# A change to a kernel

A Trainium2 kernel in Tile. Each change is traced through the code before it is run; then its result is given, and at the end why.

## The inputs

From the reference program:

~~~python
D_MODEL = 1024
BATCH = 1
SEQ = 2048
DEPTH = 1
N_MIXERS = 3
HEAD_DIM = 64
N_HEADS = D_MODEL // HEAD_DIM
REL_BUCKETS = 32
REL_MAX_DIST = 2048
Q_BLOCK = 128
LN_EPS = 1e-5
GLA_HEADS = 4
GLA_DK = D_MODEL // 2 // GLA_HEADS
GLA_DV = D_MODEL // GLA_HEADS
GLA_GATE_RANK = 16
GLA_TAU = 16.0
GLA_CHUNK = 64
GLA_IN = 2 * GLA_HEADS * GLA_DK + 2 * GLA_HEADS * GLA_DV + GLA_GATE_RANK
NSA_KV_GROUPS = 4
NSA_Q_PER_KV = N_HEADS // NSA_KV_GROUPS
CMP_LEN = 32
CMP_STRIDE = 16
CMP_HIDDEN = 256
SEL_LEN = 64
SEL_TOP = 16
WIN_LEN = 512
NSA_IN = N_HEADS * HEAD_DIM + 6 * NSA_KV_GROUPS * HEAD_DIM + 3 * N_HEADS
DIL_GROUPS = ((128, 1), (512, 4), (2048, 16))
DIL_IN = len(DIL_GROUPS) * 3 * N_HEADS * HEAD_DIM
D_FF = 2816
CONV_W = 3
DN_ALPHA = (2 * DEPTH) ** 0.25
DN_BETA = (8 * DEPTH) ** -0.25
kernel_name = "hybrid_gla_nsa_dilated_deepnorm"
_drawn_inputs = setup_inputs
def setup_inputs(seed: int = 0) -> dict:
    key = jax.random.key(seed)
    keys = iter(jax.random.split(key, 32))
    def nrm(shape, std):
        return std * jax.random.normal(next(keys), shape, jnp.float32)
    n_a, n_b, n_c = (len(range(m, DEPTH, N_MIXERS)) for m in range(N_MIXERS))
    D = D_MODEL
    hd = N_HEADS * HEAD_DIM
    return {
        'x': nrm((BATCH, SEQ, D), 1.0),
        'c': nrm((BATCH, D), 1.0),
        'rel_table': nrm((REL_BUCKETS, N_HEADS), 0.5),
        'mod_w': nrm((DEPTH, 2, D, 3 * D), 0.5 * D ** -0.5),
        'mod_b': nrm((DEPTH, 2, 3 * D), 0.02),
        'ln_g': 1.0 + nrm((DEPTH, 2, D), 0.02),
        'ln_b': nrm((DEPTH, 2, D), 0.02),
        'gla_w_in': nrm((n_a, D, GLA_IN), D ** -0.5),
        'gla_w_a2': nrm((n_a, GLA_GATE_RANK, GLA_HEADS * GLA_DK), GLA_GATE_RANK ** -0.5),
        'gla_b_a': nrm((n_a, GLA_HEADS * GLA_DK), 0.1),
        'gla_norm_g': 1.0 + nrm((n_a, GLA_DV), 0.02),
        'gla_w_o': nrm((n_a, GLA_HEADS * GLA_DV, D), DN_BETA * (GLA_HEADS * GLA_DV) ** -0.5),
        'nsa_w_in': nrm((n_b, D, NSA_IN), D ** -0.5),
        'nsa_cmp_pe': nrm((n_b, 2, CMP_LEN, HEAD_DIM), 0.1),
        'nsa_cmp_w1': nrm((n_b, 2, CMP_LEN * HEAD_DIM, CMP_HIDDEN), (CMP_LEN * HEAD_DIM) ** -0.5),
        'nsa_cmp_b1': nrm((n_b, 2, CMP_HIDDEN), 0.02),
        'nsa_cmp_w2': nrm((n_b, 2, CMP_HIDDEN, HEAD_DIM), CMP_HIDDEN ** -0.5),
        'nsa_w_o': nrm((n_b, hd, D), DN_BETA * hd ** -0.5),
        'dil_w_in': nrm((n_c, D, DIL_IN), D ** -0.5),
        'dil_w_o': nrm((n_c, hd, D), DN_BETA * hd ** -0.5),
        'ffn_w_up': nrm((DEPTH, D, 2 * D_FF), D ** -0.5),
        'ffn_conv_w': nrm((DEPTH, CONV_W, D_FF), CONV_W ** -0.5),
        'ffn_conv_b': nrm((DEPTH, D_FF), 0.02),
        'ffn_w_down': nrm((DEPTH, D_FF, D), DN_BETA * D_FF ** -0.5),
    }
def setup_inputs(seed=0):
    import zlib
    import numpy as np
    out = dict(_drawn_inputs(seed))
    spreads = {}
    factors = {'gla_b_a': 3.161, 'gla_norm_g': 21.464, 'ffn_conv_b': 8.0}
    for name, (base, spread) in spreads.items():
        noise = np.random.default_rng([zlib.crc32(name.encode()), seed]).standard_normal(out[name].shape)
        drawn = base * np.exp(spread * noise) if base else spread * noise
        out[name] = __import__('jax').numpy.asarray(drawn.astype(out[name].dtype))
    for name, factor in factors.items():
        out[name] = (out[name] * factor).astype(out[name].dtype)
    return out
~~~

## The kernel

This version passes the check below. Parts that the changes do not touch are left out, as marked.

~~~python
from contextlib import ExitStack
import concourse.bass as bass
import concourse.tile as tile
from concourse import mybir
from concourse.masks import make_identity
from concourse._compat import with_exitstack
F32 = mybir.dt.float32
F32R = mybir.dt.float32r
U32 = mybir.dt.uint32
AF = mybir.ActivationFunctionType
ALU = mybir.AluOpType
PSUM = bass.MemoryType.PSUM
DRAM = bass.MemoryType.DRAM
P = 128
D = 1024
S = 2048
KT = D // P
NH = 4
DV = 256
TB = 512
NTB = S // TB
CH = 64
DFF = 2816
NJ = DFF // P
# ... lines 25 to 55 left out
):
    nc = tc.nc
    load = nc.sync.dma_start
    store = nc.sync.dma_start
# ... lines 60 to 62 left out
    hlp = ctx.enter_context(tc.tile_pool(name="hlp", bufs=4))
    t2p = ctx.enter_context(tc.tile_pool(name="t2p", bufs=5))
    zp = ctx.enter_context(tc.tile_pool(name="zp", bufs=4))
    ps = ctx.enter_context(tc.tile_pool(name="ps", bufs=1, space=PSUM))
    dram = ctx.enter_context(tc.tile_pool(name="dram", bufs=1, space=DRAM))
# ... lines 68 to 73 left out
    def psum(tag, bufs=1):
        return ps.tile([P, 512], F32, tag=tag, name="ps_" + tag, bufs=bufs)
    def raw_tile(name="raw"):
        return rawp.tile([P, 1024], F32, tag="raw", name=name)
    def z_tile(name="z"):
        return zp.tile([P, 1024], F32, tag="z", name=name)
# ... lines 80 to 87 left out
        return hlp.tile([P, 2, 1024], F32R, tag=tag, name="hl", bufs=2 if tag == "h2" else 1)
    def split(h, l, src, lsrc=None):
# ... lines 90 to 92 left out
        return nc.vector.tensor_tensor(l, src if lsrc is None else lsrc, h.bitcast(F32), op=ALU.subtract)
# ... lines 94 to 97 left out
    stream = []
# ... lines 99 to 105 left out
    def load_unit():
        src = stream[len(stream_loads)][0]
        raw = src() if callable(src) else raw_tile()
        dst = raw if callable(src) or len(src.shape) == 2 else raw.rearrange("p (n x) -> p n x", n=4)
        gate = stream[len(stream_loads)][3]
        stream_loads.append(None if callable(src) else load(dst, src))
        if gate is not None:
            rv = raw.rearrange("p (k c) -> p k c", k=2)
            nc.vector.tensor_tensor(rv, rv, gate()[:, None, :].to_broadcast([P, 2, 512]), op=ALU.mult)
        loaded.append(raw)
    def issue(n):
        while len(issued) < min(n, len(stream), stop[0]):
            src, keep_in, kept, _ = stream[len(issued)]
            if kept is not None:
                hl = hl_tile()
                stream_loads.append(load(hl.bitcast(F32), kept))
                issued.append(hl)
                continue
            if not loaded:
                load_unit()
            raw = loaded.pop(0)
            hl = hl_tile()
            accs["hl"] = split(hl[:, 0], hl[:, 1], raw)
            if keep_in is not None:
                store(keep_in, hl.bitcast(F32))
            issued.append(hl)
# ... lines 132 to 157 left out
    nc.gpsimd.affine_select(out=maskf, in_=maskf, pattern=[[1, P]], compare_op=ALU.is_ge, fill=0.0,
                            base=0, channel_multiplier=-1)
# ... lines 160 to 184 left out
    qk_d = [[dram.tile([P, 1024], F32, name=f"qk_d{t}_{h}") for h in range(NH)] for t in range(NTB)]
    e_d = [[dram.tile([P, 1024], F32, name=f"e_d{t}_{h}") for h in range(NH)] for t in range(NTB)]
# ... lines 187 to 189 left out
    def mod_load(t, s, pr, q):
        src = mws[s, 2 * pr:2 * pr + 2, q // 2, :, q % 2 * 512:q % 2 * 512 + 512]
# ... lines 192 to 242 left out
    def gate_end(s, gs):
        mb = raw_tile("graw")
        load(mb, mbg[s:s + 1].partition_broadcast(P))
        for hf in range(2):
# ... lines 247 to 250 left out
    X_AT = ((0, 0), (1, 0), (1, 1), (0, 1))
    def x_raw(hf, n, pr, r):
        half, b = X_AT[n]
        load(r, xm2_d[2 * hf + b][2 * half + pr].rearrange("p k t -> p (k t)"))
    def x_pre(hf, pr):
        b11, b21, b22, b12 = [(raw_tile if hf == 0 else z_tile)("xp") for _ in range(4)]
# ... lines 257 to 270 left out
    def x_stage(up, hf, i):
        raws = []
        for pr in range(2):
            if hf == 0 and i in PROD[:4]:
                r = u_tile(up, "xs")[:, 0:1024]
            else:
                r = z_tile("xs")
# ... lines 278 to 286 left out
    def x_fill(pool, X, i, raws, tiles=()):
        X[i] = []
        for pr in range(2):
            t = tiles[pr] if tiles else x_tile(pool, i)
            split(t[:, 0], t[:, 1], raws[pr])
            for k in range(2):
                X[i].append((t[:, 0, k * 512:k * 512 + 512], t[:, 1, k * 512:k * 512 + 512]))
    def add(eng, o, a, b, op=ALU.add):
        return eng.tensor_tensor(o, a, b, op=op)
    SUB = ALU.subtract
    lo, hi = slice(0, 512), slice(512, 1024)
    def w_load(hf, j):
        wu, wg = raw_tile("wu"), raw_tile("wg")
        load(wu, wup[2 * j])
        load(wg, wup[2 * j + 1])
        return dict(hf=hf, j=j, wu=wu, wg=wg, d2=wh_d[j], d3=ws_d[j])
    def w_sums1(W):
        if W["hf"] == 0:
            W["s3"] = t2p.tile([P, 512], F32, tag="t2", name="s3")
            add(nc.vector, W["s3"], W["wu"][:, lo], W["wg"][:, lo], SUB)
        add(nc.vector, W["wg"][:, lo], W["wg"][:, lo], W["wg"][:, hi])
    def w_h0(W):
        W["h0"] = hl_tile("h0")
        split(W["h0"][:, 0], W["h0"][:, 1], W["wu"])
    def w_sums2(W):
        if W["hf"] == 0:
            add(nc.vector, W["wu"][:, lo], W["wg"][:, lo], W["wu"][:, lo], SUB)
            add(nc.vector, W["wu"][:, hi], W["wu"][:, hi], W["wu"][:, lo], SUB)
    def w_h2(W):
        W["h2"] = hl_tile("h2")
        if W["hf"] == 0:
            split(W["h2"][:, 0], W["h2"][:, 1], W["wu"])
            if W["d2"] is not None:
                store(W["d2"], W["h2"].bitcast(F32))
        else:
            load(W["h2"].bitcast(F32), W["d2"])
    steps = {}
    pos = [0]
    def at_unit(u, fn, *a):
        steps.setdefault(u, []).append((fn, a))
    def run_to(p):
        while steps:
# ... lines 329 to 331 left out
            for fn, a in steps.pop(u):
# ... lines 333 to 344 left out
    def w_h3(W):
        W["h3"] = h3_pool[0].tile([P, 2, 512], F32R, tag="h3", name="h3")
        if W["hf"] == 0:
            split(W["h3"][:, 0], W["h3"][:, 1], W["s3"])
            if W["d3"] is not None:
                store(W["d3"], W["h3"].bitcast(F32))
        else:
            load(W["h3"].bitcast(F32), W["d3"])
    def w_h1(W):
        W["h1"] = hl_tile("h1")
        split(W["h1"][:, 0], W["h1"][:, 1], W["wg"])
    WHERE = (("h0", 0), ("h0", 1), ("h2", 1), ("h1", 1), ("h1", 0), ("h2", 0), ("h3", 0))
    def w_parts(W, i):
        h, half = WHERE[i]
        t = W[h]
        return [(t[:, 0, half * 512 + k * P:half * 512 + k * P + P],
                 t[:, 1, half * 512 + k * P:half * 512 + k * P + P]) for k in range(4)]
# ... lines 362 to 366 left out
    def keep(po, name):
        t = t2p.tile([P, 512], F32, tag="t2", name=name)
        with tc.high_priority(offset=300):
            return t, nc.scalar.copy(t, po)
# ... lines 371 to 373 left out
    if True:
# ... lines 375 to 382 left out
        made = set()
        xrow = x.rearrange("(t p) d -> t p d", p=P)
# ... lines 385 to 391 left out
        def heads2(hp):
            return wab[12 * hp + 4:12 * hp + 8].rearrange("n p (u x) -> u p n x", u=4)
        for src in (wab[16], wab[17], *[heads2(0)[u] for u in range(4)], wab[18], wab[19]):
            stream.append((src, None, None, None))
        RAW = {0: 0, 1: 2, 3: 6}
        vraw = {}
        for hf in range(2):
            for i in PROD:
                for u in range(2):
                    src = wab[12 * ((RAW[i] + u) // 4) + (RAW[i] + u) % 4] if i in RAW else wvc_d[i][u]
# ... lines 402 to 408 stand in the diff
            two = [xbp.tile([P, 2, 1024], F32, tag="xb", name="mraw", bufs=6) for q in range(2)]
            w = [two[q // 2][:, q % 2] for q in range(4)]
            for q in range(4):
                mod_load(w[q], 0, pr, q)
            if pr == 0:
                load_unit()
                load_unit()
            xr = z_tile("xraw")
# ... lines 417 to 421 left out
        load_unit()
        start_loads(1)
        def spin(n, pm, after=None):
            for _ in range(n):
# ... lines 426 to 430 left out
        def at_decays(u, tb, heads):
            at_unit(u - 2, a3_load, tb)
            at_unit(u, decays, tb, heads)
# ... lines 434 to 441 left out
        mod_cols(0, 0, range(4), start[0][0], [dk for dk in range(KT) if dk not in dict(PE_ROWS)], seq=seq)
# ... lines 443 to 458 left out
        def make_waw():
            wv = waw.rearrange("p k (r c) -> p k r c", r=3)
            wb = war[:, :, None, :].to_broadcast([P, KT, 3, 16])
            cast = nc.scalar.copy(wv[:, :, :, 0:16], wb)
# ... lines 463 to 467 left out
        def make_w2s():
            w2r = t2p.tile([96, 512], F32, tag="t2", name="w2r")
            load(w2r, wa2)
            order(nc.scalar.copy(w2s, w2r), accs["last"])
# ... lines 472 to 480 left out
        a3, edir = {}, {}
        def a3_load(tb):
            assert ("a", tb) in made
            a3[tb] = t2p.tile([P, TB], F32R, tag="t2", name="A3")[0:96]
            load(a3[tb].bitcast(F32), a3_d[tb])
        def decays(tb, heads):
# ... lines 487 to 491 left out
            assert ("a", tb) in made
            A3 = a3.pop(tb)
            for h in heads:
# ... lines 495 to 497 left out
                az = t2p.tile([P, TB], F32, tag="t2", name="az")
                mn = t2p.tile([P, TB], F32, tag="t2", name="mn")
                nc.scalar.activation(mn, lg, AF.Identity, bias=bah)
                i0 = nc.scalar.activation(az, mn, AF.Abs)
                if h == heads[0]:
                    order(ld, i0)
                order(nc.scalar.activation(az, az, AF.Exp, scale=-1.0), ld)
# ... lines 505 to 520 stand in the diff
                nc.tensor.matmul(pa[0:96], w[:, kt], xs[kt][0], start=first and kt == kts[0], stop=False)
                nc.tensor.matmul(pa[0:96], w[:, kt], xs[kt][1], start=False, stop=last and kt == kts[-1])
        def evac_a(pa, tb):
            A3 = t2p.tile([96, TB], F32R, tag="t2", name="A3")
            nc.scalar.copy(A3, pa[0:96])
            nc.vector.tensor_tensor(A3[32:64], pa[32:64], A3[32:64].bitcast(F32), op=ALU.subtract)
            store(a3_d[tb], A3.bitcast(F32))
            made.add(("a", tb))
        def keep_a(pa, hf):
            t = t2p.tile([96, TB], F32, tag="t2", name="ak")
            nc.scalar.copy(t, pa[0:96])
            store(ak_d[hf], t)
            made.add(("ak", hf))
            return t
        def ak_back(hf):
            assert ("ak", hf) in made
# ... lines 537 to 542 left out
        def gate_rows(tb, X):
            w = accs.pop("waw")
            pa = psum("w", 4)
            if tb == 2:
                mm_a(pa, w, X[0], range(4))
                ak = keep_a(pa, 1)
                pa = psum("w", 4)
                mm_a(pa, w, [None] * 4 + X[1], range(4, KT))
            else:
                ak = ak_back(tb // 2)
                mm_a(pa, w, X[4] + X[2], range(KT))
            add(nc.vector, ak, ak, pa[0:96])
            evac_a(ak, tb)
        def x_put(X, i, pr, raw, t=None):
            if t is None:
                t = xp_tile(i)
            if X[i] is None:
                X[i] = [None] * 4
            split(t[:, 0], t[:, 1], raw)
            for k in range(2):
                X[i][2 * pr + k] = t[:, 0, k * 512:k * 512 + 512], t[:, 1, k * 512:k * 512 + 512]
# ... lines 564 to 587 left out
        def qk_out(tb, h, pq, pk):
            t = raw_tile("qk")
            nc.scalar.copy(t[:, 0:512], pq)
            nc.scalar.copy(t[:, 512:1024], pk)
            store(qk_d[tb][h], t)
            made.add(("qk", tb, h))
        X = [None] * 7
        x1 = []
        def gemm_start():
            banks = [psum("mm", 4) for _ in range(4)]
            pq, pk, pa = psum("w", 4), psum("w", 4), psum("w", 4)
# ... lines 599 to 601 left out
            def make(pr):
# ... lines 603 to 610 left out
                for k in range(2):
# ... lines 612 to 615 left out
                    hi = nc.scalar.activation(t[:, 0, sl], r, AF.Identity, bias=b, scale=a)
# ... lines 617 to 619 left out
                    else:
                        rr = r
                        hi = nc.scalar.activation(r, r, AF.Identity, bias=b, scale=a)
# ... lines 623 to 626 left out
                for th, tl, rr in los:
                    lo = nc.vector.tensor_tensor(tl, rr, th.bitcast(F32), op=ALU.subtract)
                    if pr < 2:
                        seq(lo)
                return hi, lo
# ... lines 632 to 634 left out
            hi, lo = make(0)
            mod_row1(0, 1, start[1][0], hi)
            mod_cols(0, 1, range(4), start[1][0], range(1, 2), seq)
            accs["last"] = lo
            issue(3)
            order(accs["copy"], hi)
# ... lines 641 to 643 left out
            hi = next(decay_w)
            next(decay_w, None)
            for pr in range(4):
                if pr < 3:
                    load_unit()
                    if pr < 2:
                        start_loads(pr + 2)
                        mod_row1(0, pr + 2, start[pr + 2][0], hi)
# ... lines 652 to 655 left out
                if pr == 3:
                    load_unit()
                    load_unit()
# ... lines 659 to 676 left out
                if pr < 3:
                    hi, lo = make(pr + 1)
                    accs["last"] = lo
                mm_a(pa, waw, xm, kts, pr in (0, 2), pr in (1, 3))
                if pr == 1:
                    keep_a(pa, 0)
                if pr == 2:
                    make_w2s()
                if pr < 3:
                    issue(4 + pr)
# ... lines 687 to 690 left out
            X[0], X[1] = xm[0:4], xm[4:8]
            issue(6 + AHEAD)
            ak = ak_back(0)
            add(nc.vector, ak, ak, pa[0:96])
# ... lines 695 to 709 left out
        def v_raw(q):
            two = [xbp.tile([P, 2, 1024], F32, tag="xb", name="vraw", bufs=6) for _ in range(2)]
            vraw[q] = [t[:, k] for t in two for k in range(2)]
            for n, r in enumerate(vraw[q]):
                load(r, wab[12 * (n // 2) + (2 * n + q) % 4])
        def v_sums(q):
# ... lines 716 to 718 left out
            issue(8 + q + 1)
# ... lines 720 to 727 left out
        def t_first(pr):
            b11, b21, b12, b22 = tok(pr)
            add(nc.vector, b11, b12, b11, SUB)
            x_put(X, 4, pr, b11)
            add(nc.vector, b11, b22, b11, SUB)
            x_put(X, 5, pr, b11)
        def t_6(pr):
            b11, b21, b12, b22 = tok(pr)
            add(nc.vector, b12, b22, b12, SUB)
            x_put(X, 6, pr, b12)
        def t_3(pr):
            b11, b21, b12, b22 = tok(pr)
            add(nc.vector, b21, b21, b11, SUB)
            x_put(X, 3, pr, b21)
        def t_2(pr):
            x_put(X, 2, pr, tok(pr)[3])
        def v_out(tb, t, c, src):
            store(v_d[tb][t][c], src)
        def v_group(hf, X):
            A = [psum("mm", 4) for _ in range(4)]
            C = p1 = u2 = u3 = None
            def ev_half(name):
                two = [ev_tile(name) for _ in range(2)]
                return [two[t // 2][:, t % 2 * 512:t % 2 * 512 + 512] for t in range(4)]
            for i in PROD:
                if i in (1, 4):
                    C = [psum("w", 4) for _ in range(4)]
                bank = C if i in (1, 4, 2) else A
                fresh = i in (0, 1, 4)
                for u in range(2):
                    w = unit()
                    wv = w.rearrange("p s (k c) -> p s k c", k=2)
                    for t in range(4):
                        tk = slice(t * P, t * P + P)
                        for k in range(2):
                            xh, xl = X[i][2 * u + k]
# ... lines 764 to 768 left out
                if i == 0:
                    p1 = [t2p.tile([P, 512], F32, tag="t2", name="p1") for _ in range(4)]
                elif i == 5:
                    u2 = ev_half("u2")
                elif i == 6:
                    u3 = ev_half("u3")
                for t in range(4):
                    if i in (0, 5, 6):
                        dst = {0: p1, 5: u2, 6: u3}[i][t]
                        with tc.high_priority(offset=300):
                            nc.scalar.copy(dst, A[t])
# ... lines 780 to 785 left out
                    if i == 3:
                        vt = t2p.tile([P, 512], F32, tag="t2", name="vt")
                        with tc.high_priority(offset=300):
                            nc.scalar.copy(vt, A[t])
                        v_out(tb, t, 1, vt)
                    if i == 2:
# ... lines 792 to 801 stand in the diff
            done_x(p, 3)
        def r_up(p, after=None):
# ... lines 804 to 809 stand in the diff
            else:
                a = nc.scalar.activation(p["r0"][:, 512:1024], p["pa"], AF.Silu)
                nc.scalar.activation(p["r0"][:, 0:512], p["r0"][:, 0:512], AF.Silu)
# ... lines 813 to 826 stand in the diff
            raws = []
            assert ("xp", 0) in made and ("xp", 1) in made
            for pr in range(2):
                r = z_tile("xs")
                half_k, b = X_AT[i] if i < 4 else (0, 0)
                load(r, xm1_d[2 + b][2 * half_k + pr] if i < 3 else xt1_d[i][pr])
# ... lines 833 to 835 left out
        def done_x(p, i):
            if p["refill"] is not None:
                for pr, r in enumerate(staged.pop(0)):
                    x_put(p["refill"], i, pr, r)
                if nexts:
                    x_stage1(nexts.pop(0))
        def r_iter(W, Wn, prev, X, refill):
            p = dict(W=W, X=X, refill=refill)
            def prod(i, po, first):
                mmk(po, w_parts(W, i), X[i], first)
                done_x(p, i)
            pa = p["pa"] = psum("mm", 4)
            prod(0, pa, True)
            p1, _ = keep(pa, "p1")
            if Wn is not None:
                w_sums1(Wn)
            if prev is not None:
                r_gate(prev)
            w_h1(W)
            tick()
            pb = psum("mm", 4)
            prod(1, pb, True)
            p["r0"] = ev_tile("r0")
            add(nc.vector, p["r0"][:, 0:512], pb, p1)
            if Wn is not None:
                w_h0(Wn)
            tick()
            prod(5, pa, False)
            p["u2"], u2i = keep(pa, "u2")
            if Wn is not None:
                w_sums2(Wn)
            if prev is not None:
                r_up(prev, u2i)
            if Wn is not None:
                w_h2(Wn)
            tick()
            pc = p["pc"] = psum("w", 4)
            prod(4, pc, True)
            tick()
            prod(6, pa, False)
            u3, u3i = keep(pa, "u3")
            accs["u3"] = u3i
            p["r1"] = ev_tile("r1")
            add(nc.vector, p["r1"][:, 512:1024], pc, u3)
            if prev is not None:
                r_end(prev, u3i)
            if Wn is not None:
                w_h3(Wn)
            tick()
            return p
        rw = {}
        def r_first(hf):
            rw["W"] = r_load(hf, 0)
        def r_first1():
            w_sums1(rw["W"])
            w_h0(rw["W"])
        def r_first2():
            w_sums2(rw["W"])
            w_h2(rw["W"])
# ... lines 895 to 907 stand in the diff
            r_gate(prev)
            r_up(prev)
            r_end(prev)
        def x_prep(pr):
            b11, b12, b21, b22 = [z_tile("xp") for _ in range(4)]
            for r, tb, p in ((b11, 2, pr), (b12, 3, pr), (b22, 3, pr + 2), (b21, 2, pr + 2)):
# ... lines 914 to 924 left out
            store(xt1_d[3][pr], b21)
            made.add(("xp", pr))
        gs1 = {}
        def mods(q):
            if q >= 8 and q % 4 not in held[q // 4]:
                held[q // 4][q % 4] = z_tile("mraw")
# ... lines 931 to 937 stand in the diff
        stop[0] = NS["v0"]
        gemm_start()
        T_AT = (0, 1, 2, 3, 4, 5, 6, 8, 9)
        for u, f, pr in zip(T_AT, (t_first, v_sums2, t_6, t_6, v_sums2, t_3, t_3, t_2, t_2), (1, 0, 0, 1, 1, 0, 1, 0, 1)):
            at_unit(V0 + u, f, pr)
        R_AT = ((8, 11, 12), (43, 45, 46))
        for hf in range(2):
            for u, f, a in zip(R_AT[hf], (r_first, r_first1, r_first2), ((hf,), (), ())):
                at_unit(V0 + u, f, *a)
        WAW_AT = (11, 45, 52)
        for u in WAW_AT:
# ... lines 949 to 955 stand in the diff
        for pr in range(2):
            at_unit(XP_AT[pr], x_prep, pr)
        XN1 = [None] * 7
        held = [{} for pr in range(4)]
        load(lnc, lncol)
        load(cw_sb, cw)
# ... lines 962 to 964 left out
        for n in range(16):
            at_unit(M_AT[n], mods, n)
        for n in range(4):
            at_unit(MF_AT[n], mod_fin, 1, n)
        at_unit(62, mod2)
        at_unit(GR_AT[1], gate_rows, 2, XN1)
        at_unit(GR_AT[2], gate_rows, 3, XN1)
        G_AT = (54, 55, 56, 57, 58, 59, 60, 61, 65)
# ... lines 973 to 979 stand in the diff
        stop[0] = NS["v0"]
        at_unit(R0 + 14, lambda: (load_unit(), load_unit()))
        at_unit(R0 + 16, lambda: (stop.__setitem__(0, NS["v1"]), issue(NS["v0"] + 1)))
# ... lines 983 to 1001 stand in the diff
            return pools["act"].tile([P, 2, 1024], F32R, tag="xg", name="xg", bufs=5)
        def get(key, pr):
            kind, tb = key
            assert kind == "Q" or ("g", tb, pr) in made
            t = xg_tile()
            r = early.pop((key, pr), None)
            if r is None:
                r = raw_tile("xraw")
                load(r, xm1_d[tb][pr] if kind == "Q" else g_d[tb][pr])
            split(t[:, 0], t[:, 1], r)
            xs = operand.setdefault(key, [])
            for k in range(2):
                xs.append((t[:, 0, k * 512:k * 512 + 512], t[:, 1, k * 512:k * 512 + 512]))
        def open_act():
            xax.close()
            pools["act"] = actx.enter_context(tc.tile_pool(name="actp", bufs=1, reuse_waits="tile"))
            for pr in range(4):
                get(("Q", 1), pr)
        r_group(1, XN1, None, open_act)
        assert pos[0] == B0, pos
        evx.close()
        ab = abx.enter_context(tc.tile_pool(name="ab", bufs=1, side="right", reuse_waits="tile"))
        actp = pools["act"]
        attm = [ab.tile([P, 2, P], F32, name=f"attm{i}") for i in range(4)]
        for t in attm:
            nc.vector.memset(t, 0.0)
        S32 = ab.tile([P, 2, NH, DV], F32, name="S32")
# ... lines 1029 to 1043 stand in the diff
            nc.gpsimd.tensor_copy(el[:, 0], ev[:, :, 0, CH - 1])
            nc.gpsimd.tensor_copy(el[:, 2], ev[:, :, 1, CH - 1])
            nc.gpsimd.tensor_tensor(el[:, 1], el[:, 0], el[:, 2], op=ALU.mult)
            Q32 = H["Q"] = ab.tile([P, 4, 192], F32, tag="Q32", name="Q32", bufs=2)
            qv = qk[:, 0].rearrange("p (s c t) -> p s c t", s=4, c=2)
            nc.vector.scalar_tensor_tensor(Q32[:, :, 0:64], qv[:, :, 0], QSCALE, ev[:, :, 0], op0=ALU.mult, op1=ALU.mult)
            nc.vector.scalar_tensor_tensor(Q32[:, :, 128:192], qv[:, :, 1], QSCALE, ev[:, :, 1], op0=ALU.mult, op1=ALU.mult)
# ... lines 1051 to 1053 left out
            nc.vector.tensor_tensor(K[:, 0], qk[:, 1], E[:, 1], op=ALU.mult)
# ... lines 1055 to 1058 left out
        def head_v(H):
            key = H["tb"], H["h"] // 2
            if key not in vpair:
                vpair[key] = []
                for s in range(4):
                    v = ab.tile([P, 2, DV], F32, tag="v", name="v", bufs=8)
                    load(v, v_d[key[0]][s][key[1]].rearrange("p (n c) -> p n c", n=2))
# ... lines 1066 to 1072 stand in the diff
            for s in range(4):
                nc.tensor.transpose(pt[:, s * P:s * P + P], H["KK"][:, s * P:s * P + P], ident)
            H["KT"] = t2p.tile([P, TB], F32, tag="t2", name="KTt")
            with tc.high_priority(offset=0):
                nc.scalar.copy(H["KT"], pt)
        def head_a(H, g):
            KI, Q = H["KI"], H["Q"]
            pa = psum("w", 4)
            pav = pa[:, 0:384].rearrange("p (s c) -> p s c", s=2)
            for i in range(2):
                s = 2 * g + i
                nc.tensor.matmul(pav[:, i], KI[:, s * P:s * P + P], Q[:, s], start=True, stop=True)
# ... lines 1085 to 1089 left out
            H.setdefault("at", []).append(am)
        def head_i(H):
            H["S"] = [S32[:, H["tb"] % 2, H["h"]] if H["tb"] > 0 else None]
        def head_b(H, g):
# ... lines 1094 to 1098 left out
            for s in ss:
                po, old = pst[:, s % 2 * DV:s % 2 * DV + DV], H["S"][s]
                new = (S32[:, (H["tb"] + 1) % 2, h] if s == 3 else
                       ab.tile([P, DV], F32, tag="St", name="St", bufs=6))
# ... lines 1103 to 1108 left out
        def head_c(H, g):
            h, v, Q = H["h"], H["v"], H["Q"]
            if g == 0:
                H["on"] = zp.tile([P, 4, DV], F32, tag="z", name="on")
# ... lines 1113 to 1116 left out
            for i in range(2):
# ... lines 1118 to 1121 left out
                if st is not None:
                    nc.tensor.matmul(pos_, Q[:, s, 0:128], st, start=False, stop=True)
            with tc.high_priority(offset=0):
                nc.scalar.copy(on[:, 2 * g:2 * g + 2].rearrange("p s c -> p (s c)"), po)
# ... lines 1126 to 1133 left out
        def head_d(H, e):
            on, sr = H["on"], H["sr"]
# ... lines 1136 to 1138 left out
            with tc.high_priority(offset=0):
                nc.vector.scalar_tensor_tensor(sr[:, e], pt, ng_sb[:, e:e + 1], sr[:, e], op0=ALU.mult, op1=ALU.mult)
            if e == 0:
                return
            made.add(("g", H["tb"], H["h"]))
            if H["tb"] in DIRECT:
                early[("O", H["tb"]), H["h"]] = sr.rearrange("p s c -> p (s c)")
            else:
                store(g_d[H["tb"]][H["h"]].rearrange("p (s c) -> p s c", s=2), sr)
        def normalise(z, after=None):
# ... lines 1149 to 1159 left out
        def ln1(tb, t, zs, after=None):
            normalise(zs[t], after)
            store(zn_d[tb * 4 + t], zs[t])
        cols = {}
        def ln1_col(tb, zs, pr):
            z = cols[tb, pr] = z_tile("zc")
            for t in range(4):
                load(z[:, t * 256:t * 256 + 256], zn_d[tb * 4 + t][:, pr * 256:pr * 256 + 256])
        def ln1_kt(tb, zs, kt, by_act=False):
            pr, k = kt // 2, kt % 2
            pt = psum("w", 4)
            for t in range(4):
                src = (cols[tb, pr][:, t * 256 + k * P:t * 256 + k * P + P] if zs is None else
                       zs[t][:, kt * P:kt * P + P])
                nc.tensor.transpose(pt[:, t * P:t * P + P], src, ident)
# ... lines 1175 to 1178 left out
                nc.vector.tensor_scalar(xt, pt, A2[:, kt:kt + 1], B2[:, kt:kt + 1], op0=ALU.mult, op1=ALU.add)
            store(xm2_d[tb][pr][:, k], xt)
            made.add(("x", tb, kt))
        def ln1_out(tb, zs, prs, by_act=False):
            for pr in prs:
                ln1_col(tb, zs, pr)
                for k in range(2):
                    ln1_kt(tb, zs, 2 * pr + k, by_act)
        zs_of = {}
# ... lines 1188 to 1194 stand in the diff
            key = "Q", tb
            for ps_ in range(2):
                banks = [psum("mm", 4) for _ in range(4)]
                outs = [raw_tile("qk") for _ in range(2)]
                for u in range(4):
                    def done(n):
                        if u == 3:
                            with tc.high_priority(offset=300):
                                i = nc.scalar.copy(outs[n // 2][:, n % 2 * 512:n % 2 * 512 + 512], banks[n])
                            drained.append(i)
                            if n % 2 == 1:
                                store(qk_d[tb][2 * ps_ + n // 2], outs[n // 2])
                                made.add(("qk", tb, 2 * ps_ + n // 2))
                        quarter(n)
                    s_part(banks, u, operand[key], done=done)
        def o_segment(tb):
            gated = operand["O", tb]
            for half in range(2):
                cs_ = slice(half * 512, half * 512 + 512)
                banks = [psum("mm", 4) for _ in range(4)]
                for u in range(4):
                    w = unit()
                    wv = w.rearrange("p s (k c) -> p s k c", k=2)
                    for t in range(4):
# ... lines 1219 to 1223 left out
                        if u == 3:
                            zs = zs_of[tb]
                            with tc.high_priority(offset=300):
                                i = nc.vector.scalar_tensor_tensor(zs[t][:, cs_], zs[t][:, cs_], ALPHA, banks[t],
# ... lines 1228 to 1231 left out
        def first_w():
            first["W"] = w_load(0, 0)
            first["x"] = [raw_tile("xs") for pr in range(2)]
# ... lines 1235 to 1241 left out
        def part_end():
            abx.close()
            late_up["up"] = ctx.enter_context(tc.tile_pool(name="up", bufs=1, side="right", reuse_waits="tile"))
# ... lines 1245 to 1247 left out
        def x_first(pr):
            up, X0 = late_up["up"], late_up["X0"]
            assert all(("x", b, 2 * p + k) in made for b in range(2) for p in (pr, 2 + pr) for k in range(2))
            tiles = {i: x_tile(up, i) for i in (0, 4, 5, 1)}
            src = {}
            for n, i in ((0, 0), (3, 4), (2, 5), (1, 1)):
# ... lines 1254 to 1260 stand in the diff
            first["t6"].append(t6)
            add(nc.vector, t6, b22, b12, SUB)
            add(nc.vector, b12, b12, b11, SUB)
            add(nc.vector, b22, b22, b12, SUB)
            add(nc.vector, first["x"][pr], b21, b22, SUB)
            for i in PROD[:4]:
                t = tiles[i]
                X0[i] = X0[i] or []
# ... lines 1269 to 1299 stand in the diff
            for t in range(4):
# ... lines 1301 to 1310 stand in the diff
            for kind, tb in SEG:
                (q_segment if kind == "Q" else o_segment)(tb)
        assert not steps, steps
        zs_last = zs_of[NTB - 1]
        up, X0, XN = late_up["up"], late_up["X0"], [None] * 7
        actx.close()
    ur = ctx.enter_context(tc.tile_pool(name="ur", bufs=1, reuse_waits="tile"))
    if True:
        h3_pool[0] = ur
        def prod(st, i, po, first):
            mm = mmk(po, w_parts(st["W"], i), st["X"][i], first)
            if st["refill"] is not None:
                x_fill(up if i in PROD[:4] else ur, st["refill"], i, ahead_x.pop(0))
                if len(nextx) > 0:
                    ahead_x.append(x_stage(up, 1, nextx.pop(0)))
# ... lines 1326 to 1342 left out
        held = []
        def hid_out(hf, j, h0, h1):
# ... lines 1345 to 1350 left out
            a11, a21 = held.pop()
# ... lines 1352 to 1360 left out
        def hid_late():
            if late:
                o, m, a11, a12, a22 = late.pop()
# ... lines 1364 to 1368 left out
        def down_fold(m, G2):
            for n in range(2):
                r = z_tile("wd")
# ... lines 1372 to 1375 left out
        def down_sums(m):
            ra, rb = wd
            wd.clear()
            store(wc_d[0][:, m], ra[:, lo])
            store(wc_d[1][:, m], rb[:, lo])
            store(wc_d[2][:, m], rb[:, hi])
            t3 = t2p.tile([P, 512], F32, tag="t2", name="wt3")
            add(nc.vector, t3, rb[:, hi], ra[:, hi], SUB)
            store(wc_d[6][:, m], t3)
            add(nc.vector, ra[:, hi], ra[:, hi], ra[:, lo], SUB)
            store(wc_d[4][:, m], ra[:, hi])
            add(nc.vector, ra[:, lo], rb[:, hi], ra[:, hi], SUB)
            store(wc_d[5][:, m], ra[:, lo])
            add(nc.vector, rb[:, lo], rb[:, lo], ra[:, lo], SUB)
            store(wc_d[3][:, m], rb[:, lo])
        def prev_gate(p):
            prod(p, 3, p["pa"], False)
            add(nc.vector, p["h0"], p["h0"], p["pa"], ALU.mult)
# ... lines 1394 to 1403 left out
        W = first["W"]
        def x_halves(i):
            X0[i] = []
            for pr in range(2):
                t = x_tile(ur, i)
                half, b = X_AT[i] if i < 4 else (0, 0)
                for k in range(2):
                    r = hid_tile("xs")
                    load(r, xm2_d[b][2 * half + pr][:, k] if i < 3 else xt_d[0][i][pr][:, k * 512:k * 512 + 512])
# ... lines 1413 to 1419 left out
        todo = {3 + pr: [(ln1_out, NTB - 1, None, (pr,), True)] for pr in range(4)}
        todo |= {9: [(x_pre, 1, 0)], 12: [(x_pre, 1, 1)]}
        prev = None
        for n in range(2 * NJ):
            hf, j = divmod(n, NJ)
            Wn = w_load((n + 1) // NJ, (n + 1) % NJ) if n + 1 < 2 * NJ else None
            if n == NJ - 2:
                for _ in range(2):
                    ahead_x.append(x_stage(up, 1, nextx.pop(0)))
            st = dict(j=j, hf=hf, W=W, X=X0 if hf == 0 else XN, refill=XN if n == NJ - 1 else None)
            pa = st["pa"] = psum("mm", 4)
            prod(st, 0, pa, True)
            p1, _ = keep(pa, "p1")
            if hf == 1 and j % 2 == 1:
                down_fold(j // 2, G2)
            if Wn is not None:
                w_sums1(Wn)
            if prev is not None:
                prev_gate(prev)
# ... lines 1439 to 1448 left out
            if Wn is not None:
                w_h0(Wn)
            conv_b(st["h0"], U, 0, j)
            prod(st, 5, pa, False)
            st["u2"], u2i = keep(pa, "u2")
# ... lines 1454 to 1458 left out
            if Wn is not None:
                w_sums2(Wn)
            if prev is not None:
                prev_up(prev)
            if Wn is not None:
                w_h2(Wn)
            if prev is not None:
                conv_b(prev["h1"], prev["U"], 1, prev["j"])
            pc = st["pc"] = psum("w", 4)
            prod(st, 4, pc, True)
            prod(st, 6, pa, False)
# ... lines 1470 to 1491 left out
            prev, W = st, Wn
# ... lines 1493 to 1506 left out
        for half in range(2):
# ... lines 1508 to 1558 left out
        for half in range(2):
# ... lines 1560 to 1577 left out
        for half in range(2):
# ... lines 1579 to 1584 left out
        for half in range(2):
# ... lines 1586 to 1590 left out
    INTO = {0: ("A", 0, 0, False), 1: ("C", 0, 0, True), 4: ("C", 1, 1, False), 5: ("A", 0, 1, False),
# ... lines 1592 to 1596 left out
    for p in range(2):
        bank = {"A": [None] * 4, "C": [None] * 4}
        for i in ORDER:
            kind, b, half, whole = INTO[i]
# ... lines 1601 to 1649 left out
def _layout(i):
# ... lines 1651 to 1664 left out
    for hf in range(2):
        units += pairs(wo[:, hf * 512:hf * 512 + 512])
    wu = f(i["ffn_w_up"])[0]
# ... lines 1668 to 1672 left out
    return dict(
# ... lines 1674 to 1678 left out
        wab=np.stack(units), wa=win[:, 3072:3088].reshape(KT, P, 16).transpose(1, 0, 2),
# ... lines 1680 to 1701 left out
~~~

## The check

Each version is built for the chip and then run in the instruction-level simulator with its race detector on. The run must end, and the outputs must be finite and agree with the reference within bounds. A version can fail by a data race, a semaphore race, a deadlock, NaN or inf, wrong values, a read of memory that it has not written, or a refusal by the build. The simulator fills memory that was never written with NaN and refuses most reads of bytes that still belong to an earlier tile. Tile gives a tile its slot at its first write; tiles of one tag take their slots in the order in which the code first writes them, while other ready work may be reordered; a deadlock over slots is found when the kernel is built.

## Change 1, to the kernel above

~~~diff
--- before.py
+++ after.py
@@ -402,7 +402,7 @@
                     if hf == 0 and i in (0, 1, 5, 4):
                         src = lambda u=u, k={0: 0, 1: 1, 5: 0, 4: 3}[i]: vraw[u][k]
                     stream.append((src, None, None, None))
-        V0, R0, V1, R1, B0 = 0, 14, 34, 48, 68
+        V0, R0, V1, R1, B0 = 0, 14, 34, 48, 88
         NS = {"v0": 22, "v1": 36}
         start = {}
         def start_loads(pr):
@@ -505,16 +505,11 @@
                 nc.scalar.activation(az, az, AF.Ln, bias=1.0)
                 nc.vector.scalar_tensor_tensor(mn, mn, 0.0, az, op0=ALU.min, op1=ALU.subtract)
                 nc.vector.tensor_tensor_scan(az, smask, mn, 0.0, op0=ALU.mult, op1=ALU.add)
-                if tb < 2:
-                    E1, E2 = mn, az
-                else:
-                    edir[tb, h] = ab.tile([P, 2, 512], F32, tag="E", name="E")
-                    E1, E2 = edir[tb, h][:, 0], edir[tb, h][:, 1]
+                E1, E2 = mn, az
                 nc.scalar.activation(E1, az, AF.Exp, scale=1.0 / 16.0)
                 last_exp.append(nc.scalar.activation(E2, az, AF.Exp, scale=-1.0 / 16.0))
-                if tb < 2:
-                    store(e_d[tb][h][:, lo], E1)
-                    store(e_d[tb][h][:, hi], E2)
+                store(e_d[tb][h][:, lo], E1)
+                store(e_d[tb][h][:, hi], E2)
                 made.add(("E", tb, h))
         def mm_a(pa, w, xs, kts, first=True, last=True):
             for kt in kts:
@@ -792,10 +787,12 @@
                         add(nc.vector, u2[t], C[t], u2[t])
                         v_out(tb + 1, t, 0, u2[t])
                 tick()
-        def r_load(hf, h):
-            W = dict(hf=0, half=hf, j=h, d2=None, d3=None, wu=raw_tile("wu"), wg=raw_tile("wg"))
-            load(W["wu"], wab[12 * (h // 2) + 8 + 2 * (h % 2)])
-            load(W["wg"], wab[12 * (h // 2) + 9 + 2 * (h % 2)])
+        def r_load(hf, n):
+            h, kind = n % NH, n // NH
+            W = dict(hf=0, half=hf, j=h, kind=kind, d2=None, d3=None, wu=raw_tile("wu"), wg=raw_tile("wg"))
+            base = 12 * (h // 2) + (8, 4)[kind] + 2 * (h % 2)
+            load(W["wu"], wab[base])
+            load(W["wg"], wab[base + 1])
             return W
         def r_gate(p):
             mmk(p["pa"], w_parts(p["W"], 3), p["X"][3], False)
@@ -804,6 +801,12 @@
             mmk(p["pc"], w_parts(p["W"], 2), p["X"][2], False)
             done_x(p, 2)
             add(nc.vector, p["r1"][:, 0:512], p["pc"], p["u2"])
+            tb, h = 2 * p["W"]["half"], p["W"]["j"]
+            if p["W"]["kind"]:
+                nc.scalar.copy(p["r0"][:, 512:1024], p["pa"])
+                store(qk_d[tb][h], p["r0"])
+                made.add(("qk", tb, h))
+                return
             if after is None:
                 nc.scalar.copy(p["r0"][:, 512:1024], p["pa"])
                 a = nc.scalar.activation(p["r0"], p["r0"], AF.Silu)
@@ -813,14 +816,17 @@
                 order(a, after)
             if last_exp:
                 order(a, last_exp[-1])
-            tb, h = 2 * p["W"]["half"], p["W"]["j"]
             store(r_d[tb][h], p["r0"])
         def r_end(p, after=None):
+            tb, h = 2 * p["W"]["half"], p["W"]["j"]
+            if p["W"]["kind"]:
+                store(qk_d[tb + 1][h], p["r1"])
+                made.add(("qk", tb + 1, h))
+                return
             a = nc.scalar.activation(p["r1"], p["r1"], AF.Silu)
             if after is not None:
                 order(a, after)
             last_silu.append(a)
-            tb, h = 2 * p["W"]["half"], p["W"]["j"]
             store(r_d[tb + 1][h], p["r1"])
         staged = []
         def x_stage1(i):
@@ -895,13 +901,14 @@
         def r_group(hf, X, XN, then=None):
             W, prev = rw["W"], None
             w_h3(W)
-            for h in range(NH):
-                Wn = r_load(hf, h + 1) if h + 1 < NH else None
-                if h + 1 == NH and XN is not None:
+            n = NH * (1 + hf)
+            for h in range(n):
+                Wn = r_load(hf, h + 1) if h + 1 < n else None
+                if h + 1 == n and XN is not None:
                     nexts.extend(PROD)
                     for _ in range(2):
                         x_stage1(nexts.pop(0))
-                prev = r_iter(W, Wn, prev, X, XN if h + 1 == NH else None)
+                prev = r_iter(W, Wn, prev, X, XN if h + 1 == n else None)
                 W = Wn
             if then is not None:
                 then()
@@ -931,7 +938,7 @@
                 mod_load(held[q // 4][q % 4], 1, q // 4, q % 4)
             mod_cols(1, q // 4, (q % 4,), held[q // 4])
         early = {}
-        DIRECT = (0, NTB - 1)
+        DIRECT = range(NTB)
         def get_early(pr):
             r = early[("Q", 1), pr] = z_tile("xraw")
             load(r, xm1_d[1][pr])
@@ -949,7 +956,7 @@
             at_unit(u, waw_load)
         GR_AT = (14, 48, 54)
         at_unit(GR_AT[0], gate_rows, 1, X)
-        D_AT = (17, 20, 24, 27, 51, 54, 58, 61)
+        D_AT = (17, 20, 23, 26, 50, 53, 57, 61, 69, 71, 73, 75, 77, 79, 81, 83)
         for m, u in enumerate(D_AT):
             at_decays(u, m // 4, (m % 4,))
         XP_AT = (17, 22)
@@ -973,7 +980,7 @@
         for k in range(8):
             at_unit(G_AT[k], gate_step, 0, k, gs1)
         at_unit(G_AT[8], gate_end, 0, gs1)
-        E_AT = (64, 64, 64, 64)
+        E_AT = (84, 85.7, 85.7, 85.7)
         for pr in range(4):
             at_unit(E_AT[pr], get_early, pr)
         v_group(0, X)
@@ -983,19 +990,16 @@
         at_unit(R0 + 18, lambda: issue(NS["v0"] + 2))
         r_group(0, X, XN1)
         v_group(1, XN1)
-        for _ in range(2):
-            for n in range(8):
-                stream.append((heads2(n // 4)[n % 4], None, None, None))
+        for n in range(8):
+            stream.append((heads2(n // 4)[n % 4], None, None, None))
         for n in range(8):
             stream.append((wab[24 + n], wq_d[8 + n], None, lambda n=n: gs1["acc"][:, (n // 4) * 512:(n // 4) * 512 + 512]))
-        for n in range(8):
-            stream.append((heads2(n // 4)[n % 4], None, None, None))
         for _ in range(3):
             for n in range(8):
                 stream.append((None, None, wq_d[8 + n], None))
-        at_unit(R1 + 14, lambda: (load_unit(), load_unit()))
-        at_unit(R1 + 16, lambda: (stop.__setitem__(0, 1 << 30), issue(NS["v1"] + 1)))
-        at_unit(R1 + 18, lambda: issue(NS["v1"] + 2))
+        at_unit(B0 - 6, lambda: (load_unit(), load_unit()))
+        at_unit(B0 - 4, lambda: (stop.__setitem__(0, 1 << 30), issue(NS["v1"] + 1)))
+        at_unit(B0 - 2, lambda: issue(NS["v1"] + 2))
         operand = {}
         pools = {}
         def xg_tile():
@@ -1029,15 +1033,12 @@
         vpair = {}
         def head_l(H):
             tb, h = H["tb"], H["h"]
-            if tb < 2:
-                H["E"] = ab.tile([P, 2, 512], F32, tag="E", name="E")
-                load(H["E"], e_d[tb][h].rearrange("p (s c) -> p s c", s=2))
-            assert ("qk", tb, h) in made and (tb >= 2 or ("E", tb, h) in made)
+            assert ("qk", tb, h) in made and ("E", tb, h) in made
+            H["E"] = ab.tile([P, 2, 512], F32, tag="E", name="E")
+            load(H["E"], e_d[tb][h].rearrange("p (s c) -> p s c", s=2))
             H["qk"] = ab.tile([P, 2, 512], F32, tag="qk", name="qk")
             load(H["qk"], qk_d[tb][h].rearrange("p (s c) -> p s c", s=2))
         def head_s(H):
-            if H["tb"] >= 2:
-                H["E"] = edir.pop((H["tb"], H["h"]))
             E, qk = H["E"], H["qk"]
             el = H["el"] = smp.tile([P, 3, 4], F32, tag="el", name="el", bufs=6)
             ev = E[:, 0].rearrange("p (s c t) -> p s c t", s=4, c=2)
@@ -1066,7 +1067,7 @@
                     vpair[key].append(v)
             H["v"] = [v[:, H["h"] % 2] for v in vpair[key]]
         def head_r(H):
-            H["sr"] = ab.tile([P, 2, 512], F32, tag="sr", name="sr", bufs=2)
+            H["sr"] = ab.tile([P, 2, 512], F32, tag="sr", name="sr", bufs=4)
             load(H["sr"], r_d[H["tb"]][H["h"]].rearrange("p (s c) -> p s c", s=2))
         def head_t(H):
             pt = psum("w", 4)
@@ -1188,7 +1189,12 @@
         def load_z(tb):
             zs = zs_of[tb] = []
             for t in range(4):
-                z = z_tile() if tb == NTB - 1 else actp.tile([P, D], F32, tag="zs", name="zs", bufs=4)
+                if tb == NTB - 1:
+                    z = z_tile()
+                elif tb == 1 and t in (1, 2):
+                    z = ab.tile([P, D], F32, tag="zs2", name="zs", bufs=2)
+                else:
+                    z = actp.tile([P, D], F32, tag="zs", name="zs", bufs=5)
                 load(z, xrow[tb * 4 + t])
                 zs.append(z)
         def q_segment(tb):
@@ -1254,7 +1260,7 @@
                 if i < 2:
                     src[i] = tiles[i][:, 1].bitcast(F32)
                 else:
-                    src[i] = actp.tile([P, D], F32, tag="zs", name="xs", bufs=4)
+                    src[i] = actp.tile([P, D], F32, tag="zs", name="xs", bufs=5)
                 x_raw(0, n, pr, src[i])
             b11, b12, b22, b21 = [src[i] for i in (0, 4, 5, 1)]
             t6 = u_tile(up, "xs")[:, 0:1024]
@@ -1269,31 +1275,28 @@
                 split(t[:, 0], t[:, 1], src[i])
                 for k in range(2):
                     X0[i].append((t[:, 0, k * 512:k * 512 + 512], t[:, 1, k * 512:k * 512 + 512]))
-        H_AT = (1, 3.75, 6.5, 9.25, 12, 14.75, 17.5, 20.25, 23, 25.75, 28.5, 31.25, 33.75, 36.5, 39.25, 42)
-        D2_AT = (22, 24.75, 27.5, 30.25, 33, 35.75, 38.5, 41.25)
-        STEP = (-1, 0, 2, 2.25, 2.5, 2, 2.75, 3.25, 3.5, 4, 5.25, 5.5, 5.5, 7.5, 7.75)
+        H_AT = (0.25, 2.25, 4.25, 6.25, 8.25, 10.25, 12.25, 14.25, 16.25, 18.25, 20.25, 22.25, 24.25, 26.25, 28.25, 30.25)
+        STEP = (-1, 0, 0.75, 1, 1.25, 0.5, 1, 1.5, 1.75, 1, 2.25, 2.5, 2.5, 3.25, 3.5)
         for m in range(16):
             H = dict(tb=m // 4, h=m % 4, last=m // 4 == NTB - 1)
             u = B0 + H_AT[m]
-            if m >= 8:
-                at_decays(B0 + D2_AT[m - 8], m // 4, (m % 4,))
             for k, (f, *a) in zip(STEP, ((head_l,), (head_s,), (head_t,), (head_a, 0), (head_a, 1), (head_v,), (head_i,), (head_b, 0),
                                          (head_b, 1), (head_r,), (head_c, 0), (head_c, 1), (head_n,), (head_d, 0), (head_d, 1))):
                 if f is head_r and m in (2, 14):
-                    k = 6
+                    k = 1
                 at_unit(u + k, f, H, *a)
-        SEG = (("Q", 1), ("Q", 2), ("O", 0), ("Q", 3), ("O", 1), ("O", 2), ("O", 3))
-        GET = ((4, 5, 6, 7), (12, 13, 14, 17), (20, 21, 22, 23), (28, 29, 30, 31), (36, 37, 38, 39), (44, 45, 47, 49.8))
+        SEG = (("Q", 1), ("O", 0), ("O", 1), ("O", 2), ("O", 3))
+        GET = ((4, 5, 7, 8), (14, 15, 16, 17), (22, 23, 24, 25), (30, 31, 32, 33))
         for n, key in enumerate(SEG[1:]):
             for pr in range(4):
                 u = GET[n][pr]
                 if key[0] == "O":
                     u = max(u, H_AT[4 * key[1] + pr] + STEP[-1] + 0.05)
                 at_unit(B0 + u, get, key, pr)
-        LZ_AT = (15, 31, 39, 48)
-        BY_ACT = ((0, 0, 0, 0, 0, 0, 0, 0), (0, 1, 0, 1, 0, 1, 0, 1), (0, 0, 0, 0, 0, 0, 0, 0))
-        LN_AT = ((23, 23, 23.5, 23.5), (39, 39, 39.5, 39.5), (47, 47, 47.5, 47.5))
-        LT_AT = ((26, 26.25, 26.5, 26.75, 27, 27.25, 27.5, 27.75), (40, 40.25, 40.5, 40.75, 41, 41.25, 41.5, 41.75), (49, 49.25, 49.5, 49.75, 50, 50.25, 50.5, 50.75))
+        LZ_AT = (8, 17, 25, 32)
+        BY_ACT = ((0, 1, 0, 1, 0, 1, 0, 1), (0, 1, 0, 1, 0, 1, 0, 1), (0, 1, 0, 1, 0, 1, 0, 1))
+        LN_AT = ((16, 16, 16.25, 16.25), (24, 24, 24.25, 24.25), (32, 32, 32.25, 32.25))
+        LT_AT = ((17, 17.25, 17.5, 17.75, 18, 18.25, 18.5, 18.75), (25, 25.25, 25.5, 25.75, 26, 26.25, 26.5, 26.75), (33, 33.25, 33.5, 33.75, 34, 34.25, 34.5, 34.75))
         for tb in range(NTB):
             at_unit(B0 + LZ_AT[tb], load_z, tb)
         for tb in range(3):
@@ -1301,10 +1304,10 @@
                 at_unit(B0 + LN_AT[tb][t], lambda tb, t: ln1(tb, t, zs_of[tb]), tb, t)
             for kt in range(KT):
                 at_unit(B0 + LT_AT[tb][kt], lambda tb, kt: ln1_kt(tb, zs_of[tb], kt, BY_ACT[tb][kt]), tb, kt)
-        LU_AT = (14.9, 14.95)
+        LU_AT = (4.7, 6.7)
         for u in LU_AT:
             at_unit(B0 + u, load_unit)
-        F_AT = (49, 50, 52, 53, 54)
+        F_AT = (33, 34, 36, 37, 38)
         for u, f, a in zip(F_AT, (first_w, part_end, x_first, first_w1, first_w2), ((), (), (1,), (), ())):
             at_unit(B0 + u, f, *a)
         with tc.manual_schedule(engines={getattr(mybir.EngineType, e) for e in ('PE',)}):
~~~

### Trace

1. The diff, in order.
   - B0 goes 68→88.
   - `decays` writes E to `mn`/`az` and stores to `e_d` for every tb; the `ab` tiles go.
   - `r_load`, `r_up` and `r_end` gain a `kind` that writes `qk_d` from r0/r1.
   - `r_group` runs 4 or 8 iterations.
   - `DIRECT` covers all tb. D_AT has 16 entries. E_AT is 84/85.7.
   - The stream loses two runs of `heads2`; the unit gates move to B0-6, -4 and -2.
   - `head_l`/`head_s` always load E. Tag "sr" goes 2→4.
   - `load_z`: tag "zs" goes 4→5, and a new tag "zs2" has 2.
   - H_AT, STEP, SEG, GET, LZ_AT, LN_AT, LT_AT, LU_AT and F_AT are compressed.

2. Unit counts. `r_iter` has five ticks. hf=0: 4*5=20, so 14→34. hf=1: 8*5=40, so 48→88, which matches `assert pos[0] == B0`. Segments: Q1 is 0-7, O0 8-15, O1 16-23, O2 24-31, O3 32-39, each 2 halves of 4 units. The stream holds 8 for Q1, 8 for O0 and 24 for O1 to O3: 40 in all, in agreement.

3. Does kind 1 take the right weights? h=0: base 4, wu=wab[4], wg=wab[5]. h=3: base 12+4+2=18, so 18 and 19. `heads2(hp)` takes wab[12hp+4..12hp+7], and `q_segment` puts banks 0,1 (blocks n=0,1) into one head's q and k. So wu is q and wg is k, and r0/r1 hold q in the low half and k in the high half, for tb=2 and tb=3. Those are the keys that SEG no longer makes. The high half of r0 is copied from `p["pa"]` after `r_gate` has added product 3. Closed.

4. Does every E exist before `head_l`? For tb=2, D_AT is 69, 71, 73, 75, with `a3_load` at 67, 69, 71, 73. At unit 69 the decays step (m=8) was registered before the load of m=9, so the pop comes before the new entry. A3 of tb 2 and 3 is made by `gate_rows` at 48 and 54. The last E is at 83, before B0. Closed by those units.

5. Tag "t2", 5 slots, beside the denser decays. At unit 69 (second tick of an iteration) the live ones are s3, the previous u2, A3, az and mn: five. At unit 73 (first tick) p1 is live as well, so az waits for p1, which is freed by `add(nc.vector, p["r0"][:, 0:512], pb, p1)`. That add needs product 1 only, and no later t2 tile. At units 71 and 75 the previous u2 has been read by `r_up`, leaving s3, the new u2, A3, az and mn. No cycle appears.

6. Step at B0-0.75: `head_l` of m=0 is at 88+0.25-1=87.25, and it calls `ab.tile`, while `ab` is bound after `r_group(1, ...)`. Is it run inside the last tick? The body of `tick` and the comparison in `run_to` are left out. The earlier version had this step at exactly B0. Nothing rests on it.

7. Operands of the O segments. `get` of ("O",0) comes at max(GET, H_AT+3.55): 4, 5.8, 7.8, 9.8; pr 3 is first read at unit 11. ("O",1): 14, 15, 16, 17.8, needed by 19. ("O",3): 30, 31, 32, 33.8; pr 3 is needed at unit 35. Tag "xg" has 5 slots: Q1 takes four, the fifth goes at 4, and the one at 5.8 needs Q1 pr 0, last read at unit 4. Closed.

8. Tag "sr", 4 slots. `head_r` of m is at H_AT+1 and `get` frees it from H_AT+3.55. For ("O",3): m=12..15 take sr at 25.25, 27.25, 29.25, 31.25. Head 12's tile is held until 30, and head 11's was freed at 25.8. At most four are live at once. Closed.

9. Tag "z" in part B: `zp` has `bufs=4`, and `z_tile` and `H["on"] = zp.tile([P, 4, DV], F32, tag="z", name="on")` share it. At B0 the four z tiles of `get_early` are read by `get(("Q", 1), pr)` in `open_act` and freed. Middle trip, m=7: "on" at 14.25+2.25=16.5, used through `head_d` at 17.75. Heads are 2 units apart, so one or two such tiles live.

10. Last trip, m=15: is a z slot there for its "on"? H_AT[15]=30.25 and STEP of `head_c` 0 is 2.25, so it is written at B0+32.5. LZ_AT[3]=32, so `load_z(3)` runs at B0+32, and `z = z_tile() if tb == NTB - 1` takes four z tiles, each first written by `load(z, xrow[...])`. In code order the four zs come before head 15's "on". Tiles of one tag get slots in that order, so the four zs fill all four slots once head 14's "on" (30.5, done by 31.75) is free, and head 15's "on" is the fifth.

11. Can any of the four zs be released before it? They are `zs_of[3]`, updated by `nc.vector.scalar_tensor_tensor(zs[t][:, cs_], ...)` at u == 3 of both O3 halves, units 35 and 39, and kept as `zs_last`. No read ends their life before unit 35. Unit 35 multiplies by `gated` of pr 3, which is `operand["O", 3]` from `get` at 33.8, split from `early[("O",3), 3]`, the sr tile of head 15. `head_d` writes that sr from `H["on"]` of head 15.

12. The chain: "on"(15) waits for a zs(3) slot; zs(3) waits for the O3 matmuls; those wait for the operand; the operand waits for "on"(15). Does reordering break it? The PE is under `manual_schedule`, and the order of first writes within a tag is fixed; high priority on the ACT copy does not give it a slot. The `last` flag in H is used in left-out lines, but the "on" allocation is printed and unconditional under `g == 0`.

13. Did the old numbers have this cycle? Old H_AT[15]=42 plus 5.25 gives 47.25, with LZ_AT[3]=48. "on" came first, and a zs load merely waited for its release after 49.75. The new tables invert the order by half a unit.

14. Other load_z: tb=1 at 17 takes "zs" for t=0,3 and "zs2" for t=1,2. tb=0 at 8 took four of five "zs", freed after LN/LT near 18.75, without needing tb=1. No second cycle shows. Whether the space growth in `ab` and `actp` fits cannot be told, because pool sizes are left out.

15. Weighing: the z cycle is certain on every schedule and falls in the build's slot allocation. The `ab` binding at 87.25 and the space are only open. The forecast is a deadlock over the z slots, between `load_z(3)` at B0+32 and head 15's `head_c` at B0+32.5.

Verdict before the run: it deadlocks (chance of passing: 5 in 100).

### Result

The version deadlocked.

~~~text
DeadlockException: Deadlock detected!
Tile xs_6923 (needed by I-6924, InstDMACopy from kernel.py::254) is waiting for a slot of tag 'zs' of pool 'actp' (bufs=5); all of that tag's slots are held by xs_6921, zs_6151, zs_6153, zs_6155, zs_6157.
Tile on_6788 (needed by I-6795, InstTensorCopy from kernel.py::1126) is waiting for a slot of tag 'z' of pool 'zp' (bufs=4); all of that tag's slots are held by z_6722, z_6724, z_6726, z_6728.
Tile hl_6997 (needed by I-6998, InstDMACopy from kernel.py::121) is waiting for a slot of tag 'h2' of pool 'hlp' (bufs=2); all of that tag's slots are held by hl_6658, hl_6839.
Tile hl_7046 (needed by I-7047, InstDMACopy from kernel.py::121) is waiting for a slot of tag 'h1' of pool 'hlp' (bufs=1); all of that tag's slots are held by hl_6752.
Tile hl_7075 (needed by I-7076, InstTensorCopy from kernel.py::90) is waiting for a slot of tag 'h0' of pool 'hlp' (bufs=1); all of that tag's slots are held by hl_6939.
If the tiles on a line above must be live at the same time, raise bufs= for their tag or give some of them another tag.
  line 1701, in kernel: with _tile.TileContext(nc) as tc:
~~~

## Trying a fix

Steps 10 to 13 found this: on_6788 is head 15's "on", and z_6722, z_6724, z_6726 and z_6728 are the tiles of load_z(3). LZ_AT[3]=32 precedes its head_c at 32.5. The load must come after that write and before unit 35.

~~~diff
--- before.py
+++ after.py
@@ -1294,5 +1294,5 @@
                     u = max(u, H_AT[4 * key[1] + pr] + STEP[-1] + 0.05)
                 at_unit(B0 + u, get, key, pr)
-        LZ_AT = (8, 17, 25, 32)
+        LZ_AT = (8, 17, 25, 33)
         BY_ACT = ((0, 1, 0, 1, 0, 1, 0, 1), (0, 1, 0, 1, 0, 1, 0, 1), (0, 1, 0, 1, 0, 1, 0, 1))
         LN_AT = ((16, 16, 16.25, 16.25), (24, 24, 24.25, 24.25), (32, 32, 32.25, 32.25))
~~~

At B0+33 head 15's "on" already has its z slot, and head_d frees it at 33.75, before unit 35 needs the zs tiles. The zs and hl lines look like consequences: zs of tb 2 frees with the transposes up to 34.75, which the PE reaches after head 15. The first_w and part_end offsets match the old order. Space and left-out users of z remain as risks. Chance of passing: 77 in 100.

The patched version passed the check.

The run confirms that `LZ_AT = (8, 17, 25, 33)` cures the fault, though not on a chip, where the patched version was not run; it gives up one unit of lead on the last x load. "The load must come after that write" is too strong: a separate tag for "on" would also break the cycle. "Which the PE reaches after head 15" holds only from 33.5 on: the transposes at 33 and 33.25 precede `head_d`. The forecast's risk over z users guesses at left-out lines.

## Why change 1 failed

First writes of one tag keep code order. A group that fills every slot and stays live until a later operation therefore may not be placed ahead of a tile of the same tag which that operation needs, directly or through a chain. The rule comes from Tile's stated slot order, and the message bears it out. The older tables kept it by three quarters of a unit, 47.25 for the last "on" against 48 for the load.

On a chip. The build stops while the instructions are being ordered, so no program exists and nothing reaches a chip.

The trace in hindsight. The trace's forecast was right. Steps 10 to 12 decided it, and step 13 recounts correctly why the older order was safe. Step 6 left the binding of `ab` open; the result settles it, since the build traced past that point to the ordering stage. Step 14 left space open; the patched version keeps "sr" at 4, "zs" at 5 and "zs2" at 2 and passes, which settles it. Step 12 set the `last` flag aside because the "on" allocation is printed and does not depend on it, and the message bears that out. The "zs" line does not contradict step 14: the patched version passes with the "zs" count and the transposes unchanged, so that line was no separate cycle.

To carry over. When schedule tables are compressed, list for each shared tag the first-write positions of all its users. A group that fills every slot and lives until a later operation must not come before a tile of the same tag which that operation needs, directly or through a chain.
